# A change to a kernel

A Trainium2 kernel in raw Bass. Each change is traced through the code before it is run; then its result is given, and at the end why.

## The inputs

From the reference program:

~~~python
D_MODEL = 1024
BATCH = 1
SEQ = 256
DEPTH = 2
CHUNK = 64
D_MIX = D_MODEL
D_POOL = D_MIX // 2
POOL_WINDOWS = (2, 4, 8, 16)
N_POOL_GROUPS = len(POOL_WINDOWS)
POOL_GROUP = D_POOL // N_POOL_GROUPS
D_MLSTM = D_MIX - D_POOL
N_MLSTM_HEADS = 4
MLSTM_HEAD_DIM = D_MLSTM // N_MLSTM_HEADS
CONV_WIDTH = 4
D_IN = D_POOL + 4 * D_MLSTM + 2 * N_MLSTM_HEADS
D_FF_DENSE = ((8 * D_MODEL // 3 + 127) // 128) * 128
N_EXPERTS = 8
TOP_K = 2
D_FF_EXPERT = 7 * D_MODEL // 2
N_DENSE_LAYERS = (DEPTH + 1) // 2
N_MOE_LAYERS = DEPTH // 2
ALPHA = (2 * DEPTH) ** 0.25
BETA = (8 * DEPTH) ** -0.25
LN_EPS = 1e-5
kernel_name = "hybrid_pool_mlstm_moe_deepnorm"
_drawn_inputs = setup_inputs
def setup_inputs(seed: int = 0) -> dict:
    key = jax.random.key(seed)
    ks = jax.random.split(key, 24)
    f32 = jnp.float32
    H = N_MLSTM_HEADS
    nrm = lambda k, shape, scale: jax.random.normal(k, shape, f32) * scale
    x = nrm(ks[0], (BATCH, SEQ, D_MODEL), 1.0)
    w_in = nrm(ks[1], (DEPTH, D_MODEL, D_IN), D_MODEL ** -0.5)
    gate_bias0 = jnp.concatenate([jnp.zeros((H,), f32), jnp.linspace(3.0, 6.0, H, dtype=f32)])
    b_gates = gate_bias0[None, :] + nrm(ks[2], (DEPTH, 2 * H), 0.1)
    conv_w = nrm(ks[3], (DEPTH, CONV_WIDTH, 2 * D_MLSTM), CONV_WIDTH ** -0.5)
    conv_b = nrm(ks[4], (DEPTH, 2 * D_MLSTM), 0.02)
    pool_w = nrm(ks[5], (DEPTH, N_POOL_GROUPS, POOL_GROUP, POOL_GROUP), POOL_GROUP ** -0.5)
    pool_scale = 1.0 + nrm(ks[6], (DEPTH, D_POOL), 0.1)
    mlstm_g = 1.0 + nrm(ks[7], (DEPTH, D_MLSTM), 0.1)
    w_out = nrm(ks[8], (DEPTH, D_MIX, D_MODEL), BETA * D_MIX ** -0.5)
    ln1_g = 1.0 + nrm(ks[9], (DEPTH, D_MODEL), 0.05)
    ln1_b = nrm(ks[10], (DEPTH, D_MODEL), 0.02)
    ln2_g = 1.0 + nrm(ks[11], (DEPTH, D_MODEL), 0.05)
    ln2_b = nrm(ks[12], (DEPTH, D_MODEL), 0.02)
    wg_dense = nrm(ks[13], (N_DENSE_LAYERS, D_MODEL, D_FF_DENSE), D_MODEL ** -0.5)
    wu_dense = nrm(ks[14], (N_DENSE_LAYERS, D_MODEL, D_FF_DENSE), D_MODEL ** -0.5)
    wd_dense = nrm(ks[15], (N_DENSE_LAYERS, D_FF_DENSE, D_MODEL), BETA * D_FF_DENSE ** -0.5)
    w_router = nrm(ks[16], (N_MOE_LAYERS, D_MODEL, N_EXPERTS), D_MODEL ** -0.5)
    b_router = nrm(ks[17], (N_MOE_LAYERS, N_EXPERTS), 0.01)
    wg_exp = nrm(ks[18], (N_MOE_LAYERS, N_EXPERTS, D_MODEL, D_FF_EXPERT), D_MODEL ** -0.5)
    wu_exp = nrm(ks[19], (N_MOE_LAYERS, N_EXPERTS, D_MODEL, D_FF_EXPERT), D_MODEL ** -0.5)
    wd_exp = nrm(ks[20], (N_MOE_LAYERS, N_EXPERTS, D_FF_EXPERT, D_MODEL), BETA * D_FF_EXPERT ** -0.5)
    return {"x": x, "w_in": w_in, "b_gates": b_gates, "conv_w": conv_w, "conv_b": conv_b,
            "pool_w": pool_w, "pool_scale": pool_scale, "mlstm_g": mlstm_g, "w_out": w_out,
            "ln1_g": ln1_g, "ln1_b": ln1_b, "ln2_g": ln2_g, "ln2_b": ln2_b,
            "wg_dense": wg_dense, "wu_dense": wu_dense, "wd_dense": wd_dense,
            "w_router": w_router, "b_router": b_router,
            "wg_exp": wg_exp, "wu_exp": wu_exp, "wd_exp": wd_exp}
def setup_inputs(seed=0):
    import zlib
    import numpy as np
    out = dict(_drawn_inputs(seed))
    spreads = {}
    factors = {'conv_b': 8.0, 'b_router': 18.616}
    for name, (base, spread) in spreads.items():
        noise = np.random.default_rng([zlib.crc32(name.encode()), seed]).standard_normal(out[name].shape)
        drawn = base * np.exp(spread * noise) if base else spread * noise
        out[name] = __import__('jax').numpy.asarray(drawn.astype(out[name].dtype))
    for name, factor in factors.items():
        out[name] = (out[name] * factor).astype(out[name].dtype)
    return out
~~~

## The kernel

This version passes the check below. Parts that the changes do not touch are left out, as marked.

~~~python
from contextlib import ExitStack
import numpy as np
import concourse.bass as bass
from concourse import mybir
F32 = mybir.dt.float32
F32R = mybir.dt.float32r
I32 = mybir.dt.int32
ALU = mybir.AluOpType
ACT = mybir.ActivationFunctionType
AX_X = mybir.AxisListType.X
P = 128
T = 256
# ... lines 13 to 17 left out
HEADS = 4
DH = 128
GROUPS = 4
# ... lines 21 to 32 left out
EBLK = F_EXP // EXP_BLOCKS
# ... lines 34 to 39 left out
WIDE, NARROW = 128, 64
# ... lines 41 to 116 left out
    slot, use, before, times = {}, {}, {}, [0] * (RING + 4)
# ... lines 118 to 129 left out
C_LT = C_IOTA + P
C_INV = C_LT + E * E
C_CE = C_INV + GROUPS * 16
# ... lines 133 to 136 left out
C_END = C_SEL + HEADS * P
R_LN = {(1, "g"): 0, (1, "b"): 16, (2, "g"): 32, (2, "b"): 48}
R_CONVB, R_POOLS, R_MG, R_CONVW = 64, 80, 88, 96
class Steps:
    def __init__(self, eng, sem, base=0):
        self.eng, self.sem, self.base, self.n = eng, sem, base, 0
    def add(self, ins):
        ins.then_inc(self.sem, 1)
        self.n += 1
    def wait(self):
        self.eng.wait_ge(self.sem, self.base + self.n)
    def then(self, ins):
        self.add(ins)
        self.wait()
def build(nc, x, w_in, b_gates, conv_w, conv_b, pool_w, pool_scale, mlstm_g, w_out, ln1_g, ln1_b, ln2_g, ln2_b,
          wg_dense, wu_dense, wd_dense, w_router, b_router, wg_exp, wu_exp, wd_exp, consts, out):
    with ExitStack() as ctx:
        def sb(name, shape, dt=F32):
            return ctx.enter_context(nc.sbuf_tensor(name, shape, dt))
        def sem(name):
# ... lines 157 to 170 left out
        cst = sb("cst", [P, C_END])
# ... lines 172 to 186 left out
        arena = sb("arena", [P, ARENA])
# ... lines 188 to 194 left out
        def carve(shape, start=None):
            if start is not None:
                at[0] = start
            n = int(np.prod(shape))
# ... lines 199 to 205 left out
        ubuf = carve([GROUPS, 16 + T])
        h_norm = [arena[:, at[0] - GROUPS * (16 + T):][:, 0:D_MLSTM],
                  arena[:, HEADS * (T + P):HEADS * (T + P) + D_MLSTM]]
        POOL_CONVS = (2, 3)
        SILU_ORDER = (0, 1, 4, 5, 2, 6, 3, 7)
        DVE_CONVS = tuple(c for c in range(8) if c not in POOL_CONVS)
        acc_pool, prod_pool = ubuf[:, 0:2, 16:], ubuf[:, 2, 16:]
        ptmp = carve([2, 16 + T])
        conv_acc = shaped(arena[:, at[0] - 2 * (16 + T):at[0] - 2 * 16], [2, T])
        v_sb = carve([TT, HEADS, DH + 1])
        sigT = carve([HEADS, T])
        par_rows, par_rows2 = sigT[0:96, 0, 0:P], sigT[0:64, 1, 0:P]
        ln_old, ln_new = (shaped(arena[:, n:n + 2 * D], [2, D]) for n in (at[0] - 2 * D, 2048))
        ln_last = shaped(raw[:, MOE_UNIT0 % RAW, :], [2, D])
# ... lines 220 to 225 stand in the diff
        head_sel = parts[0:HEADS, 4096:4096 + HEADS * P]
        negm_hi, negm_lo = (parts[0:HEADS, 4096 + HEADS * P + n * T:][:, 0:T] for n in range(2))
        y_hi, y_lo = (shaped(parts[:, n * 2048:(n + 1) * 2048], [8, T]) for n in range(2))
        cols = sb("cols", [P, 2, TT, HEADS])
        guard = sb("guard", [P, TT, HEADS])
        rden = sb("rden", [P, TT, HEADS])
        hstats = sb("hstats", [P, TT, HEADS, 6])
        hmv = sb("hmv", [P, TT, HEADS, 2])
        hstd = sb("hstd", [P, TT, HEADS])
        hrstd = sb("hrstd", [P, TT, HEADS])
        dsg = carve([TT, FBLK], 2048)
        dh_hi, dh_lo = (shaped(parts[:, n * 2048:(n + 1) * 2048], [2, 4, T]) for n in range(2))
        xt_hi, xt_lo = (x[:].rearrange("p k t -> p (k t)").rearrange("p (t d) -> p t d", t=TT) for x in (x_hi, x_lo))
# ... lines 239 to 260 left out
        def on_side(shape):
            n = int(np.prod(shape))
# ... lines 263 to 292 left out
        psum = ctx.enter_context(nc.psum_tensor("bank", [P, 8, HALF], F32))
        bank = [psum[:, n, :] for n in range(8)]
        ident = cst[:, C_ID:C_ID + P]
        tri = cst[:, C_TRI:C_TRI + P]
        ones = cst[:, C_ONES:C_ONES + P]
        ones_t = cst[0:HEADS, C_ONES:C_ONES + T]
        iota = cst[:, C_IOTA:C_IOTA + P]
        eps_col = small[:, 1:2]
        landed = [sem(f"landed{n}") for n in range(RAW)]
        fetched = [sem(f"fetched{n}") for n in range(RING + 4)]
        x_in = [sem(f"x_in{t}") for t in range(TT)]
        ident_in, consts_in, par_in, gatew_in, gateb_in, poolw_in, router_in, ln_in, out_done = map(sem, (
            "ident_in", "consts_in", "par_in", "gatew_in", "gateb_in", "poolw_in", "router_in", "ln_in", "out_done"))
        hi_ready, lo_ready, hi_first, lo_first = map(sem, ("hi_ready", "lo_ready", "hi_first", "lo_first"))
        unit_done, chunk_done, par_turned, turned, dturn, gates_mm, cols_mm, bcast_mm, score_mm, pooly_mm, pv_mm, ht_mm, \
            logit_mm, pos_mm, first_mm, gather_a, gather_b, eturn_a, eturn_b, scat_mm, st_mm, tail_mm = map(sem, (
                "unit_done", "chunk_done", "par_turned", "turned", "dturn", "gates_mm", "cols_mm", "bcast_mm", "score_mm",
                "pooly_mm", "pv_mm", "ht_mm", "logit_mm", "pos_mm", "first_mm", "gather_a", "gather_b", "eturn_a",
# ... lines 311 to 321 stand in the diff
            acc_done, out_ready, steps, count_ready, pick_a, pick_b, pickc_ready, cur_ready, work_ready, order_ready, table_ready = map(sem, (
                "par_ready", "xf_dve", "xlo_ready", "absf_ready", "rows_ready", "conv_ready", "v_ready",
                "cols_ready", "arg_ready", "w_ready", "ypool_ready", "vones_ready", "hvar_ready", "h_ready",
                "ym_ready", "ylo_ready", "var_ready", "xhat_ready", "dh_ready", "dlo_ready", "logit_ready",
                "chosen_ready", "eh_ready", "elo_a", "xgn_ready", "xgfirst_ready", "xtlo_ready", "acc_done",
                "out_ready", "steps", "count_ready", "pick_a", "pick_b", "pickc_ready", "cur_ready", "work_ready",
                "order_ready", "table_ready"))
        small_ready, gatew_zero, gatew_ready, pool_steps, convp_ready, pool_ready, mask_ready, \
            tokens_ready = map(sem, ("small_ready", "gatew_zero", "gatew_ready", "pool_steps", "convp_ready",
                                    "pool_ready", "mask_ready", "tokens_ready"))
        sel_ready, xglo_first, res_ready, routgb_ready, routsum_mm = map(sem, (
            "sel_ready", "xglo_first", "res_ready", "routgb_ready", "routsum_mm"))
        ln_last_in, mean_ready, ysa_first, ysb_first, ysx_first, ysx_ready = map(sem, (
            "ln_last_in", "mean_ready", "ysa_first", "ysb_first", "ysx_first", "ysx_ready"))
        x_d = x.rearrange("b (t p) d -> p (b t) d", p=P)
        out_d = out.rearrange("b (t p) d -> p (b t) d", p=P)
        def par_col(name, layer, k):
            if name in R_LN:
                c = R_LN[name] + DK * layer + k
            elif name == "conv_b":
                c = R_CONVB + 8 * layer + k
            elif name == "pool_scale":
                c = R_POOLS + 4 * layer + k
            elif name == "mlstm_g":
                c = R_MG + 4 * layer + k
            else:
                c = R_CONVW + (layer * TAPS + name[1]) * 8 + k
            return par[:, c:c + 1]
        SUM_BANKS = [(0, 1), (4, 5)]
        TURN_BANKS = [(2, 3), (6, 7)]
# ... lines 352 to 362 left out
        POOL_BANKS = (5, 2)
# ... lines 364 to 371 left out
        def wide_bank(n, width, rows=P):
            return psum[0:rows, n:n + -(-width // HALF), :].rearrange("p a b -> p (a b)")[:, 0:width]
# ... lines 374 to 388 left out
        def expert_source(kind, b, half, e):
            if kind == "d":
                rows = wd_exp[0, e][EBLK * b + 2 * P * half:EBLK * b + 2 * P * (half + 1), :]
                return rows.rearrange("(k p) n -> p k n", p=P) if half == PLAIN else rows.rearrange("(p j) n -> p (j n)", j=2)
# ... lines 393 to 467 left out
        def _(sp):
            def load(n, src):
                k, c = src.shape[1], src.shape[2]
# ... lines 471 to 473 left out
                sp.dma_start(dst, src).then_inc(landed[n % RAW], 16)
            for n, (kind, half) in enumerate(MIXER_KINDS):
# ... lines 476 to 483 left out
                if n == SPLIT - 1:
                    sp.dma_start(cst[:, C_TRI:], consts[:, C_TRI:]).then_inc(consts_in, 16)
# ... lines 486 to 489 left out
                    for row, m, w in ((R_CONVB, 16, conv_b), (R_POOLS, 8, pool_scale), (R_MG, 8, mlstm_g)):
# ... lines 491 to 497 left out
            def fetch(s, kind, src, landed_at):
                dst = ring[s][:, 0:width_of(kind)]
                if len(src.shape) == 3:
                    dst = dst.rearrange("p (k n) -> p k n", n=src.shape[2])
                sp.dma_start(dst, src).then_inc(landed_at[0], 16)
# ... lines 503 to 555 left out
        def _(pool):
# ... lines 557 to 581 left out
            def pooling(l, groups):
                if 0 in groups:
                    pool.wait_ge(qk_ready, 8 * (l + 1))
                    pool.wait_ge(u_ready, GROUPS * l + 1)
                    st.then(g.memset(ptmp[:, :, 0:16], 0.0))
                for gr in groups:
                    pool.wait_ge(u_ready, GROUPS * l + gr + 1)
                    st.then(g.memset(ubuf[:, gr, 0:16], 0.0))
                    u = ubuf[:, gr, :]
                    src = u
                    if gr:
                        st.wait()
                    for step in range(gr + 1):
                        sh = 1 << step
# ... lines 596 to 605 stand in the diff
                for n, c in enumerate(POOL_CONVS):
                    pool.wait_ge(zqk_ready, 8 * l + c + 1)
                    if l == 0 and n == 0:
                        pool.wait_ge(par_ready, 2)
                    acc = acc_pool[:, n, :]
                    st.then(g.tensor_scalar(acc, zqk[:, c, 0:T], par_col(("conv_w", 0), l, c), None, ALU.mult))
                    for j in range(1, TAPS):
                        st.then(g.tensor_scalar(prod_pool, zqk[:, c, j:j + T], par_col(("conv_w", j), l, c), None,
                                                ALU.mult))
                        ins = g.tensor_tensor(acc, acc, prod_pool, ALU.add)
                        if j < TAPS - 1:
                            st.then(ins)
                        else:
                            ins.then_inc(convp_ready, 1)
# ... lines 620 to 627 left out
            for l in range(LAYERS):
# ... lines 629 to 634 left out
                if l + 1 < LAYERS:
# ... lines 636 to 638 left out
                    for k in range(DK):
                        for n, gb in enumerate("gb"):
                            g.tensor_scalar(rout_gb[:, k, n * E:(n + 1) * E], rout_w[:, k, :], par_col((NORM[3][0], gb), 1, k),
# ... lines 642 to 645 left out
                    pool.wait_ge(pooly_mm, 2)
                    pool.dma_start(pool_ws, pool_w[1].rearrange("g c d -> c g d")).then_inc(poolw_in, 16)
        @block.scalar
        def _(act):
# ... lines 650 to 652 left out
            def round_unit(s, o, kind, landed_at, free):
# ... lines 654 to 656 left out
                a.copy(high(o)[:, 0:w], ring[s][:, 0:w]).then_inc(hi_ready, 1)
# ... lines 658 to 661 left out
            def round_hi(n):
# ... lines 663 to 668 left out
                if n == 0:
                    a.copy(w_hi[:, 0, 0:UNIT // 2], raw[:, 0, 0:UNIT // 2]).then_inc(hi_first, 1)
                    a.copy(w_hi[:, 0, UNIT // 2:], raw[:, 0, UNIT // 2:]).then_inc(hi_ready, 1)
                else:
                    a.copy(w_hi[:, n % HIGH, :], raw[:, n % RAW, :]).then_inc(hi_ready, 1)
            def ahead():
                round_hi(at_unit[0])
                at_unit[0] += 1
# ... lines 677 to 679 left out
            def tile(s, t):
# ... lines 681 to 683 left out
                for k in range(DK // 2):
                    src = bank[TURN_BANKS[t][0]][:, k * P:(k + 1) * P]
                    if s == 0:
                        a.copy(xf[:, t, k, :], src).then_inc(xf_act, 1)
                    else:
                        norm, l = NORM[s]
                        a.activation(xf[:, t, k, :], src, ACT.Identity, bias=par_col((norm, "b"), l, k),
                                     scale=par_col((norm, "g"), l, k)).then_inc(xf_act, 1)
# ... lines 692 to 694 left out
            def x_high(s, t, n):
                act.wait_ge(*xf_event(s, t, n))
                a.copy(x_hi[:, 4 * n:4 * n + 4, t * P:(t + 1) * P], xf[:, t, 4 * n:4 * n + 4, :]) \
                    .then_inc(xhi_ready, 1)
            def mixer(l):
                for _ in range(3):
                    ahead()
                act.wait_ge(absf_ready, l + 1)
                a.activation(r_i, bank[6][0:HEADS, 0:T], ACT.Identity, bias=gate_b[0:HEADS, l:l + 1]) \
                    .then_inc(gate_i, 1)
                a.activation(r_l, r_l, ACT.Exp, scale=-1.0).then_inc(gate_e, 1)
# ... lines 706 to 709 left out
                def copies(kind, c0):
                    for c in range(4):
                        act.wait_ge(*chunk_event(l, kind, c))
                        a.copy(zqk[:, c0 + c, PAD:], bank[c][:, 0:T]).then_inc(zqk_ready, 1)
                def silu(c):
# ... lines 715 to 722 left out
                    a.activation(qkT[:, c, :], acc, ACT.Silu, bias=par_col("conv_b", l, c)) \
                        .then_inc(qk_ready, 1)
                ahead()
                copies("q", 0)
                if l == 0:
                    act.wait_ge(consts_in, 16)
                    a.copy(head_sel, cst[0:HEADS, C_SEL:C_SEL + HEADS * P]).then_inc(sel_ready, 1)
                if l:
                    act.wait_ge(tokens_ready, TT * 2)
                silu(0)
                silu(1)
                ahead()
                ahead()
                copies("k", 4)
                silu(4)
                silu(5)
                ahead()
                silu(2)
                silu(6)
# ... lines 742 to 749 stand in the diff
                for h in range(HEADS):
                    act.wait_ge(arg_ready, HEADS * l + h + 1)
                    a.activation(decay[:, h, :], decay[:, h, :], ACT.Exp).then_inc(decay_ready, 1)
                act.wait_ge(cols_ready, l + 1)
                a.activation(guard[:].rearrange("p t h -> p (t h)"), cols[:, 1].rearrange("p t h -> p (t h)"),
                             ACT.Exp, scale=-1.0).then_inc(guard_ready, 1)
                pool_input(GROUPS - 1)
                ahead()
                ahead()
# ... lines 759 to 765 stand in the diff
                    a.activation(sigT[:, c, :], bank[c][:, 0:T], ACT.Sigmoid).then_inc(sig_ready, 1)
# ... lines 767 to 773 stand in the diff
                    act.wait_ge(ym_ready, HEADS * (TT * l + t + 1))
                    y_round(Y_PARTS[2 + t])
                ahead()
            def dense():
                def silu(b, t):
                    act.wait_ge(*dense_event("g", b, t))
                    if b:
                        act.wait_ge(dturn, TT * b)
                    w = dense_chunks(b) * P
                    a.activation(dsg[:, t, 0:w], bank[GATE_BANKS[t]][:, 0:w], ACT.Silu).then_inc(dsilu, 1)
                def hidden_hi(b, t):
                    n = dense_chunks(b)
                    act.wait_ge(dturn, TT * b + t + 1)
                    if b >= 2:
                        act.wait_ge(unit_done, dense_unit("d", b - 2, 1) + 1)
                    a.copy(dh_hi[:, b % 2, 0:n, t * P:(t + 1) * P],
                           dense_turn_bank(b, t)[:, 0:n * P].rearrange("p (j c) -> p j c", c=P)).then_inc(dhi_ready, 1)
                for unit in DENSE_ORDER[:-2]:
                    kind, b, half = unit
                    ahead()
# ... lines 794 to 800 left out
            def norm(s):
                norm_std(s, 0)
                ahead()
# ... lines 804 to 806 left out
                ahead()
            def router_tile(t):
                for n in range(2):
                    act.wait_ge(turned, 2 * (TT * 3 + t) + n + 1)
                    a.copy(xf[:, t, 4 * n:4 * n + 4, :].rearrange("p k c -> p (k c)"), bank[TURN_BANKS[t][n]]) \
                        .then_inc(xf_act, 1)
            def router_norm():
                router_tile(0)
                norm_std(3, 0)
                ahead()
# ... lines 817 to 819 left out
                ahead()
            def token_high(t):
                act.wait_ge(tokens_ready, TT * 2 + t + 1)
                a.copy(xt_hi[:, t, :], tokens[:, t, :]).then_inc(xthi_ready, 1)
            for t in range(TT):
                tile(0, t)
                ahead()
            ahead()
# ... lines 828 to 836 left out
            for t in range(TT):
                a.activation(expo[:, t, :], logit[:, t, :], ACT.Exp, bias=top[:, t:t + 1]).then_inc(expo_ready, 1)
            ahead()
            def four(x, n):
                return x[:, 4 * n:4 * n + 4, :].rearrange("p k c -> p (k c)")
            def take_both(p, q):
# ... lines 843 to 845 left out
                a.copy(xg_hi[:, ks, :], hi[:, :, 0:P])
                a.copy(xg_lo[:, ks, :], lo[:, :, 0:P])
                a.copy(xg_n[:, ks, :], hi[:, :, P:]).then_inc(xg_ready, 1)
            def take_extra(j, n):
                act.wait_ge(gather_a, gathered_extra(j, n)[0])
                a.copy(four(xg_lo, n), bank[GATHER_BANKS[1]])
                a.copy(four(xg_hi, n), bank[GATHER_BANKS[0]]).then_inc(xg_ready, 1)
            def take_b():
                act.wait_ge(gather_b, 1)
                a.copy(xg_n.rearrange("p k c -> p (k c)"), bank[FIRST_B_BANK]).then_inc(xgn_first, 1)
# ... lines 856 to 860 left out
            def hidden_high(i):
                for n in range(4):
                    js = slice(4 * n, min(4 * n + 4, ECHUNKS))
                    act.wait_ge(eturn_a, 4 * i + n + 1)
                    a.copy(eh_hi[:, js, :].rearrange("p j c -> p (j c)"), bank[WORK_A + n][:, 0:(js.stop - js.start) * P]) \
# ... lines 866 to 869 left out
            def hidden_narrow(i):
                act.wait_ge(eturn_b, i + 1)
                a.copy(eh_n.rearrange("p (h c) t -> p h c t", h=2),
                       wide_bank(GATE_B, EHALF).rearrange("p (c h t) -> p h c t", h=2, t=NARROW)).then_inc(ehn_ready, 1)
            def experts():
                for n, (p, b, stream, kind, q) in enumerate(UNITS):
# ... lines 876 to 897 left out
                    if b == 0 and step == ("A", "d", DOWN_UNITS - 1):
                        act.wait_ge(unit_done, done(n))
                        a.copy(y_a, wide_bank(SUM_A, D)).then_inc(ysa_first, 1)
                    if b == 0 and step == ("B", "d", DOWN_UNITS - 1):
                        act.wait_ge(unit_done, done(n))
                        a.copy(y_b, bank[SUM_B]).then_inc(ysb_first, 1)
                    if b == 0 and step == STEP_SLOTS:
# ... lines 905 to 907 left out
                        a.copy(scat.rearrange("p a t -> p (a t)"), bank[GATHER_BANKS[0]]).then_inc(scat_ready, 1)
                    if b == EXP_BLOCKS - 1 and step in GATHER and not last:
                        take_both(p + 1, GATHER[step])
            def extra(j):
# ... lines 912 to 918 left out
                for u, (kind, b, q) in enumerate(EXTRA):
# ... lines 920 to 927 left out
                    if kind == "u" and q == GATE_UNITS - 1:
                        for n in range(4):
                            js = slice(4 * n, min(4 * n + 4, ECHUNKS))
                            act.wait_ge(eturn_a, j * FILLS + (PAIRS * FILLS + 4 * b + n + 1))
                            a.copy(eh_hi[:, js, :].rearrange("p j c -> p (j c)"),
                                   bank[WORK_A + n][:, 0:(js.stop - js.start) * P]).then_inc(ehi_a, 1)
                    if kind == "d" and b == 0 and q == DOWN_UNITS - 1:
                        act.wait_ge(unit_done, done_extra(j, u))
                        a.copy(y_x, wide_bank(SUM_A, D)).then_inc(ysx_first, 1)
                act.wait_ge(st_mm, i + 1)
                a.copy(scat_x, bank[GATHER_BANKS[0]][:, 0:T]).then_inc(scat_ready, 1)
            for n in range(2):
                act.wait_ge(first_mm, n + 1)
                a.copy(four(xg_hi, n), bank[FIRST_BANKS[n][0]]).then_inc(xg_ready, 1)
            act.wait_ge(first_mm, 3)
            a.copy(four(xg_lo, 0), bank[FIRST_BANKS[0][1]]).then_inc(xglo_first, 1)
# ... lines 944 to 955 left out
        def _(dve):
# ... lines 957 to 959 left out
            def subtract_unit(s, o, kind, rounded, free):
# ... lines 961 to 963 left out
                v.tensor_tensor(low(o)[:, 0:w], ring[s][:, 0:w], high(o)[:, 0:w].bitcast(F32), ALU.subtract) \
# ... lines 965 to 969 left out
            def subtract_lo(n):
# ... lines 971 to 973 left out
                if n == 0:
                    dve.wait_ge(hi_first, 1)
                    v.tensor_tensor(w_lo[:, 0, 0:UNIT // 2], raw[:, 0, 0:UNIT // 2],
                                    w_hi[:, 0, 0:UNIT // 2].bitcast(F32), ALU.subtract).then_inc(lo_first, 1)
                    dve.wait_ge(hi_ready, 1)
                    v.tensor_tensor(w_lo[:, 0, UNIT // 2:], raw[:, 0, UNIT // 2:],
                                    w_hi[:, 0, UNIT // 2:].bitcast(F32), ALU.subtract).then_inc(lo_ready, 1)
# ... lines 981 to 984 left out
                v.tensor_tensor(w_lo[:, n % SPLIT, :], raw[:, n % RAW, :], w_hi[:, n % HIGH, :].bitcast(F32),
                                ALU.subtract).then_inc(lo_ready, 1)
            def ahead():
                subtract_lo(at_unit[0])
                at_unit[0] += 1
            def tile(s, t):
# ... lines 991 to 993 left out
                for k in range(DK // 2, DK):
                    src = bank[TURN_BANKS[t][1]][:, (k - 4) * P:(k - 3) * P]
                    if s == 0:
                        v.tensor_copy(xf[:, t, k, :], src).then_inc(xf_dve, 1)
                    else:
                        norm, l = NORM[s]
                        v.tensor_scalar(xf[:, t, k, :], src, par_col((norm, "g"), l, k),
                                        par_col((norm, "b"), l, k), ALU.mult, ALU.add).then_inc(xf_dve, 1)
            def x_low(s, t):
                for n in range(2):
                    dve.wait_ge(xhi_ready, 2 * TT * s + 2 * t + n + 1)
                    at_x = (slice(None), slice(4 * n, 4 * n + 4), slice(t * P, (t + 1) * P))
                    v.tensor_tensor(x_lo[at_x], xf[:, t, 4 * n:4 * n + 4, :], x_hi[at_x].bitcast(F32),
                                    ALU.subtract).then_inc(xlo_ready, 1)
            def mixer(l):
                ahead()
                for t in range(TT):
# ... lines 1011 to 1015 left out
                    ahead()
# ... lines 1017 to 1027 left out
                st.then(v.scalar_tensor_tensor(out=r_f, in0=r_f, scalar=0.0, in1=r_l, op0=ALU.min,
                                               op1=ALU.subtract))
# ... lines 1030 to 1033 left out
                st.then(v.tensor_tensor(r_i, r_i, r_l, ALU.subtract))
                st.then(v.tensor_tensor_scan(r_m, ones_t, r_i, 0.0, ALU.mult, ALU.max))
                st.then(v.tensor_scalar(negm_hi, r_m, -1.0, None, ALU.mult))
                st.then(v.scalar_tensor_tensor(out=negm_lo, in0=r_m, scalar=-1.0, in1=negm_hi.bitcast(F32),
                                               op0=ALU.mult, op1=ALU.subtract))
# ... lines 1039 to 1044 left out
                ahead()
                def conv(c):
# ... lines 1047 to 1051 left out
                    st.then(v.tensor_scalar(acc, zqk[:, c, 0:T], par_col(("conv_w", 0), l, c), None, ALU.mult))
                    for j in range(1, TAPS):
                        ins = v.scalar_tensor_tensor(out=acc, in0=zqk[:, c, j:j + T],
                                                     scalar=par_col(("conv_w", j), l, c), in1=acc,
                                                     op0=ALU.mult, op1=ALU.add)
                        if j < TAPS - 1:
                            st.then(ins)
                        else:
                            ins.then_inc(conv_ready, 1)
                conv(0)
                conv(1)
                ahead()
                ahead()
                conv(4)
                conv(5)
                ahead()
                conv(6)
                conv(7)
                dve.wait_ge(cols_mm, l + 1)
                v.tensor_copy(cols[:].rearrange("p a t h -> p (a t h)"), bank[6][:, 0:4 * HEADS]) \
                    .then_inc(cols_ready, 1)
                dve.wait_ge(cols_ready, l + 1)
                dve.wait_ge(conv_ready, len(DVE_CONVS) * (l + 1))
                dve.wait_ge(convp_ready, 2 * (l + 1))
                for h in range(HEADS):
                    dve.wait_ge(bcast_mm, 2 * l + h // 2 + 1)
                    m = bank[(7, 4)[h // 2]][:, (h % 2) * T:(h % 2 + 1) * T]
                    st.add(v.tensor_scalar(decay[:, h, 0:T], m, cols[:, 0, 0, h:h + 1], 0.0, ALU.add, ALU.min))
# ... lines 1080 to 1086 stand in the diff
                    v.scalar_tensor_tensor(out=decay[:, h, :], in0=bank[SCORE_BANKS[h]][:, 0:T + P],
                                           scalar=QK_SCALE, in1=decay[:, h, :], op0=ALU.mult, op1=ALU.mult) \
                        .then_inc(w_ready, 1)
                ahead()
                dve.wait_ge(guard_ready, l + 1)
                dve.wait_ge(pv_mm, TT * (l + 1))
                rd = rden[:].rearrange("p t h -> p (t h)")
                most = HEADS - 1
                of_t = [bank[PV_BANKS[t]][:, 0:most * (DH + 1)].rearrange("p (h d) -> p h d", h=most)[:, :, DH]
                        for t in range(TT)]
                of_last = bank[4][:, 0:TT * (DH + 1)].rearrange("p (t d) -> p t d", t=TT)[:, :, DH]
                dens = [(rden[:, t, 0:most], guard[:, t, 0:most], of_t[t]) for t in range(TT)] \
                    + [(rden[:, :, most], guard[:, :, most], of_last)]
                for rd_, gd, den in dens:
                    st.add(v.tensor_tensor(rd_, den, gd, ALU.max))
                st.wait()
                for rd_, gd, den in dens:
# ... lines 1104 to 1118 stand in the diff
                    v.tensor_tensor(y_lo[at_y], yT[at_y], y_hi[at_y].bitcast(F32), ALU.subtract) \
                        .then_inc(ylo_ready, 1)
                def head_stats(t):
                    dve.wait_ge(pv_mm, TT * l + t + 1)
                    for h in range(HEADS):
                        st.add(v.tensor_scalar(h_norm[t][:, h * DH:(h + 1) * DH],
                                               head_sums(t, h)[:, 0:DH],
                                               rden[:, t, h:h + 1], None, ALU.mult))
                    st.wait()
                    for h in range(HEADS):
                        st.add(v.bn_stats(hstats[:, t, h, :], h_norm[t][:, h * DH:(h + 1) * DH]))
                    st.wait()
                    for h in range(HEADS):
                        ins = v.bn_aggr(hmv[:, t, h, :], hstats[:, t, h, :])
                        if h < HEADS - 1:
# ... lines 1134 to 1143 stand in the diff
                    st.then(v.reciprocal(hrstd[:, t, :], hstd[:, t, :]))
                    for h in range(HEADS):
# ... lines 1146 to 1155 stand in the diff
                    for h in range(HEADS):
                        v.scalar_tensor_tensor(out=yT[:, GROUPS + h, t * P:(t + 1) * P],
                                               in0=bank[PV_BANKS[t]][:, h * P:(h + 1) * P],
                                               scalar=par_col("mlstm_g", l, h),
                                               in1=sigT[:, h, t * P:(t + 1) * P],
                                               op0=ALU.mult, op1=ALU.mult).then_inc(ym_ready, 1)
                y_low(2)
                ahead()
                y_low(3)
            def residual_half(s, t, n):
                c = slice(n * HALF, (n + 1) * HALF)
                dve.wait_ge(*sum_event(s, t, n))
                st.then(v.scalar_tensor_tensor(out=work[:, t, c], in0=tokens[:, t, c], scalar=ALPHA,
                                               in1=bank[SUM_BANKS[t][n]][:, :], op0=ALU.mult, op1=ALU.add))
                st.add(v.bn_stats(stats[:, t, n, :], work[:, t, c]))
            def normalise(s, t):
# ... lines 1172 to 1176 left out
                v.tensor_scalar(work[:, t, :], work[:, t, :], mv[:, t, 0:1], rstd[:, t, 1:2],
                                ALU.subtract, ALU.mult).then_inc(xhat_ready, 1)
            def dense():
# ... lines 1180 to 1185 left out
                def hidden_lo(b, t):
# ... lines 1187 to 1189 left out
                    v.tensor_tensor(dh_lo[at_h], dense_turn_bank(b, t)[:, 0:n * P].rearrange("p (j c) -> p j c", c=P),
                                    dh_hi[at_h].bitcast(F32), ALU.subtract).then_inc(dlo_ready, 1)
                for unit in DENSE_ORDER[:-2]:
                    kind, b, half = unit
                    ahead()
# ... lines 1195 to 1203 left out
            def norm(s):
                if s > 1:
                    dve.wait_ge(tokens_ready, TT * (s - 1))
                for t in range(TT):
# ... lines 1208 to 1210 left out
                    ahead()
# ... lines 1212 to 1219 left out
            def token_low(t):
                dve.wait_ge(xthi_ready, t + 1)
                v.tensor_tensor(xt_lo[:, t, :], tokens[:, t, :], xt_hi[:, t, :].bitcast(F32),
                                ALU.subtract).then_inc(xtlo_ready, 1)
            for t in range(TT):
                tile(0, t)
                x_low(0, t)
                ahead()
# ... lines 1228 to 1247 left out
            def row_scaled(t):
                dve.wait_ge(ln_in, 32 * 3)
                st.add(v.scalar_tensor_tensor(out=tokens[:, t, :], in0=work[:, t, :], scalar=mv[:, t, 0:1],
                                              in1=ln_rows[3][:, 0, :], op0=ALU.subtract, op1=ALU.mult))
# ... lines 1252 to 1266 left out
            ahead()
# ... lines 1268 to 1286 left out
            lt = cst[:, C_LT:C_LT + E * E].rearrange("p (e j) -> p e j", e=E)
# ... lines 1288 to 1300 left out
            st.add(v.tensor_copy(vals[:, 2 * TT, :], cst[:, C_CE:C_CE + E]))
# ... lines 1302 to 1326 left out
            def item_order():
# ... lines 1328 to 1330 left out
                st.then(v.tensor_tensor(key, count, cst[:, C_BIG:C_BIG + E], ALU.add))
# ... lines 1332 to 1336 left out
                st.then(v.tensor_tensor(sel, each(place, E), cst[:, C_RANK:C_RANK + E].unsqueeze(2)
                                        .to_broadcast([P, E, E]), ALU.is_equal))
                st.then(v.tensor_tensor(above, sel, each(cst[:, C_CE:C_CE + E], E), ALU.mult))
# ... lines 1340 to 1342 left out
            def combine_weights():
                dve.wait_ge(expo_ready, 2)
# ... lines 1345 to 1350 left out
            def item_tables(u):
# ... lines 1352 to 1362 left out
                elif u == TABLE_STEPS[3]:
                    st.add(v.memset(item_tab[:, MAX_ITEMS, :], -1.0))
                    st.add(v.tensor_copy(oval, item_tab[:, 0:E, :].rearrange("p k c -> p c k")))
                    st.then(v.tensor_tensor(flag, held, cst[:, C_CAP:C_CAP + E], ALU.is_gt))
                elif u == TABLE_STEPS[4]:
                    st.add(v.tensor_reduce(n_over_f, flag, AX_X, ALU.add))
                    st.add(v.tensor_tensor(oval[:, 0:TT, :], oval[:, 0:TT, :], each(cst[:, C_CAP:C_CAP + E], TT),
                                           ALU.subtract))
                    st.then(v.tensor_tensor_scan(frank, cst[:, C_ONES:C_ONES + E], flag, 0.0, ALU.mult, ALU.add))
# ... lines 1372 to 1412 left out
            def hidden_low(ready):
                for n in range(4):
                    js = slice(4 * n, min(4 * n + 4, ECHUNKS))
                    dve.wait_ge(ehi_a, ready + n + 1)
                    v.tensor_tensor(eh_lo[:, js, :].rearrange("p j c -> p (j c)"),
                                    bank[WORK_A + n][:, 0:(js.stop - js.start) * P],
                                    eh_hi[:, js, :].rearrange("p j c -> p (j c)").bitcast(F32),
                                    ALU.subtract).then_inc(elo_a, 1)
# ... lines 1421 to 1425 left out
            def experts():
                for n, (p, b, stream, kind, q) in enumerate(UNITS):
# ... lines 1428 to 1442 left out
                    if b == EXP_BLOCKS - 1 and step == ("A", "d", DOWN_UNITS - 1):
                        dve.wait_ge(unit_done, done(n))
                        dve.wait_ge(ysa_first, p + 1)
                        v.tensor_tensor(y_a, y_a, wide_bank(SUM_A, D), ALU.add).then_inc(ysa_ready, 1)
                    if b == EXP_BLOCKS - 1 and step == ("B", "d", DOWN_UNITS - 1):
                        dve.wait_ge(unit_done, done(n))
                        dve.wait_ge(ysb_first, p + 1)
                        v.tensor_tensor(y_b, y_b, bank[SUM_B], ALU.add).then_inc(ysb_ready, 1)
# ... lines 1451 to 1485 left out
            ahead()
            ahead()
# ... lines 1488 to 1500 left out
            def scale(t):
                dve.wait_ge(std_ready, TT * 3 + t + 1)
                st.then(v.reciprocal(rstd[:, t, 1:2], rstd[:, t, 0:1]))
            def result(t, n):
                c = slice(n * HALF, (n + 1) * HALF)
                st.then(v.scalar_tensor_tensor(out=work[:, t, c], in0=bank[TAIL_BANKS[2 * t + n]], scalar=mv[:, t, 0:1],
                                               in1=ln_last[:, 0, c], op0=ALU.subtract, op1=ALU.mult))
# ... lines 1508 to 1515 left out
            for t in range(TT):
                scale(t)
# ... lines 1518 to 1520 left out
        def _(pe):
# ... lines 1522 to 1540 left out
            def turn(s, t):
# ... lines 1542 to 1545 left out
                src = tokens if s == 0 else work
                for k in range(DK):
                    if s == 3 and k % 4 == 0:
                        pe.wait_ge(res_ready, 2 * t + k // 4 + 1)
                    last = tr(bank[TURN_BANKS[t][k // 4]][:, (k % 4) * P:(k % 4 + 1) * P],
                              src[:, t, k * P:(k + 1) * P], ident)
# ... lines 1552 to 1558 left out
            def mixer(l):
# ... lines 1560 to 1624 left out
                last.then_inc(cols_mm, 1)
# ... lines 1626 to 1633 left out
                chunks("o", 0, lambda c: (u_ready, GROUPS * l + c + 1), range(0, 2))
# ... lines 1635 to 1642 left out
                chunks("o", 0, lambda c: (u_ready, GROUPS * l + c + 1), range(2, 4))
                pe.wait_ge(w_ready, HEADS * (l + 1))
                wts = [[(decay[:, h, 0:P], 0)] for h in range(HEADS)], \
                      [[(decay[:, h, P:T], 0), (decay[:, h, T:T + P], 1)] for h in range(HEADS)]
                pe.wait_ge(vones_ready, l + 1)
                for t in range(TT):
                    for h in range(HEADS):
                        for w, s in wts[t][h]:
                            last = mm(head_sums(t, h), w, v_sb[:, s, h, :], start=s == 0, stop=s == t)
                    last.then_inc(pv_mm, 1)
                pe.wait_ge(poolw_in, 16 * (l + 1))
                def pool_maps(n):
                    for g in range(2):
                        pe.wait_ge(pool_ready, GROUPS * l + 2 * n + g + 1)
                        last = mm(bank[POOL_BANKS[n]][:, g * T:(g + 1) * T], pool_ws[:, 2 * n + g, :],
                                  ubuf[:, 2 * n + g, 16:], start=True, stop=True)
# ... lines 1659 to 1665 stand in the diff
                        for kk in range(2):
                            y = (slice(None), 2 * q + kk, slice(t * P, (t + 1) * P))
                            r = (slice(None), kk, slice(half * HALF, (half + 1) * HALF))
                            last = product(bank[SUM_BANKS[t][half]][:, :], (y_hi[y], y_lo[y]),
                                           (w[0][r], w[1][r]), q == 0 and kk == 0, q == 3 and kk == 1)
                        if (t, half) == (TT - 1, 1):
                            last.then_inc(unit_done, 1)
                        elif q == 3:
                            last.then_inc(chunk_done, 1)
                        if (t, q, half) == (1, 2, 0):
                            turn(2 * l + 1, 0)
                        elif l and (t, q, half) == (1, 3, 0):
                            logits(0, range(DK))
                            router_sums()
# ... lines 1680 to 1687 stand in the diff
                    pe.wait_ge(h_ready, HEADS * (TT * l + t + 1))
                    for h in range(HEADS):
                        last = tr(bank[PV_BANKS[t]][:, h * P:(h + 1) * P], h_norm[t][:, h * DH:(h + 1) * DH], ident)
                    last.then_inc(ht_mm, 1)
                pe.wait_ge(ylo_ready, 4 * l + 2)
                for t in range(TT):
                    for q in range(1, 4):
                        if t == 0:
                            arrived(mixer_unit(l, "w", q))
                        if q == 2:
                            pe.wait_ge(ylo_ready, 4 * l + 3 + t)
                        project(q, t)
            def dense():
# ... lines 1701 to 1832 left out
            def scatter_narrow(q, psum):
                t, n = divmod(q, 2)
                rows = slice(n * NARROW, (n + 1) * NARROW)
                return mm(psum, scat[rows, 1, t * P:(t + 1) * P], y_b[rows, :], start=False, stop=True)
# ... lines 1837 to 1882 left out
            def start_phase(p, b, stream, kind):
                i = EXP_BLOCKS * p + b
                if (stream, kind) == ("A", "g"):
# ... lines 1886 to 1890 left out
                    elif b == 0:
                        pe.wait_ge(xg_ready, gathered(p, 3)[1])
                        pe.wait_ge(xgn_ready, taken_narrow(p, 3))
                        pe.wait_ge(ysa_ready, p)
                    else:
                        pe.wait_ge(scat_ready, p + 1)
# ... lines 1897 to 1915 left out
            def experts():
                for n, (p, b, stream, kind, q) in enumerate(UNITS[:-4]):
# ... lines 1918 to 1928 left out
                    if (p, b) == (PAIRS - 1, EXP_BLOCKS - 1) and step == ("B", "u", GATE_UNITS - 1):
                        pe.wait_ge(acc_done, 4 * (PAIRS - 1))
                        pe.wait_ge(ysa_ready, PAIRS)
# ... lines 1932 to 1938 left out
                    if b == 0 and p and step in SCATTER:
                        if 0 in SCATTER[step]:
                            pe.wait_ge(scat_ready, p)
                            pe.wait_ge(ysb_ready, p)
# ... lines 1943 to 1966 left out
            def extra(j):
# ... lines 1968 to 1987 left out
                pe.wait_ge(scat_ready, i + 1)
# ... lines 1989 to 1995 left out
            pe.wait_ge(xthi_ready, TT)
# ... lines 1997 to 2005 left out
            pe.wait_ge(ysb_ready, PAIRS)
# ... lines 2007 to 2011 left out
                    scatter_narrow(q, bank[TAIL_BANKS[q]])
                with pe.Fori(0, MAX_OVER) as j:
                    with pe.If(j < n_over):
                        extra(j)
                for q in range(4):
                    scatter_tokens(q)
                    scatter_wide(q, bank[TAIL_BANKS[q]], start=False)
                    scatter_narrow(q, bank[TAIL_BANKS[q]]).then_inc(tail_mm, 1)
def constant_table():
    c = np.zeros((P, C_END), np.float32)
    c[:, C_ID:C_ID + P] = np.eye(P)
    c[:, C_TRI:C_TRI + P] = np.triu(np.ones((P, P)), 1)
    c[:, C_ONES:C_ONES + T] = 1.0
# ... lines 2025 to 2031 stand in the diff
    c[:, C_BIG] = 1000.0
    for h in range(HEADS):
        c[h, C_SEL + h * P:C_SEL + (h + 1) * P] = 1.0
    return c
_INS = ["x", "w_in", "b_gates", "conv_w", "conv_b", "pool_w", "pool_scale", "mlstm_g", "w_out", "ln1_g", "ln1_b",
        "ln2_g", "ln2_b", "wg_dense", "wu_dense", "wd_dense", "w_router", "b_router", "wg_exp", "wu_exp", "wd_exp"]
def kernel(**inputs):
    import concourse.bacc as bacc
    from concourse.bass_utils import run_bass_kernel_spmd
    nc = bacc.Bacc("TRN2", target_bir_lowering=False, num_devices=1, dynamic_dma_scratch_size=8192)
    arrays, args = {}, []
    for name in _INS:
        a = np.ascontiguousarray(inputs[name])
# ... lines 2045 to 2053 left out
~~~

## The check

Each version is built for the chip and then run in the instruction-level simulator with its race detector on. The run must end, and the outputs must be finite and agree with the reference within bounds. A version can fail by a data race, a semaphore race, a deadlock, NaN or inf, wrong values, a read of memory that it has not written, or a refusal by the build. The simulator fills memory that was never written with NaN and refuses most reads of bytes that still belong to an earlier tile.

## Change 1, to the kernel above

~~~diff
--- before.py
+++ after.py
@@ -220,6 +220,7 @@
         ln_mid = shaped(arena[:, ARENA - 2 * D:ARENA], [2, D])
         ln_rows = {1: ln_old, 2: ln_mid, 3: ln_new}
         rows = carve([4, T])
+        u_raw = rows
         qkT = carve([8, T])
         yT = qkT
         r_i, r_f, r_l, r_m = (rows[0:HEADS, n, :] for n in range(4))
@@ -311,11 +312,11 @@
                 "eturn_b", "scat_mm", "st_mm", "tail_mm"))
         xf_act, xhi_ready, gate_i, gate_e, gate_l, zqk_ready, qk_ready, u_ready, sig_ready, decay_ready, \
             guard_ready, hstd_ready, yhi_ready, std_ready, dsilu, dhi_ready, esilu, ehi_a, ehn_ready, xg_ready, xgn_first, \
-            expo_ready, ysa_ready, ysb_ready, xthi_ready, scat_ready = map(sem, (
+            expo_ready, ysa_ready, ysb_ready, xthi_ready, scat_ready, u_copied = map(sem, (
                 "xf_act", "xhi_ready", "gate_i", "gate_e", "gate_l", "zqk_ready", "qk_ready", "u_ready",
                 "sig_ready", "decay_ready", "guard_ready", "hstd_ready", "yhi_ready", "std_ready", "dsilu",
                 "dhi_ready", "esilu", "ehi_a", "ehn_ready", "xg_ready", "xgn_first", "expo_ready", "ysa_ready",
-                "ysb_ready", "xthi_ready", "scat_ready"))
+                "ysb_ready", "xthi_ready", "scat_ready", "u_copied"))
         par_ready, xf_dve, xlo_ready, absf_ready, rows_ready, conv_ready, v_ready, cols_ready, arg_ready, w_ready, \
             ypool_ready, vones_ready, hvar_ready, h_ready, ym_ready, ylo_ready, var_ready, xhat_ready, dh_ready, \
             dlo_ready, logit_ready, chosen_ready, eh_ready, elo_a, xgn_ready, xgfirst_ready, xtlo_ready, \
@@ -596,10 +597,9 @@
                         dst = ptmp[:, step % 2, :]
                         st.then(g.tensor_tensor(dst[:, 16:], src[:, 16:], src[:, 16 - sh:16 + T - sh], ALU.add))
                         src = dst
-                    st.add(g.tensor_tensor(src[:, 16:32], src[:, 16:32], cst[:, C_INV + 16 * gr:C_INV + 16 * gr + 16],
-                                           ALU.mult))
-                    st.then(g.tensor_scalar(src[:, 32:], src[:, 32:], 1.0 / (2 << gr), None, ALU.mult))
-                    g.tensor_tensor(u[:, 16:], src[:, 16:], u[:, 16:], ALU.subtract).then_inc(pool_ready, 1)
+                    st.then(g.tensor_tensor(src[:, 16:32], src[:, 16:32], cst[:, C_INV + 16 * gr:C_INV + 16 * gr + 16],
+                                            ALU.mult))
+                    g.tensor_tensor(u[:, 16:], src[:, 16:], u_raw[:, gr, :], ALU.subtract).then_inc(pool_ready, 1)
                     pool.wait_ge(pool_ready, GROUPS * l + gr + 1)
             def convs(l):
                 pool.wait_ge(absf_ready, l + 1)
@@ -742,8 +742,10 @@
                 silu(3)
                 def pool_input(c):
                     act.wait_ge(*chunk_event(l, "p", c))
-                    a.copy(ubuf[:, c, 16:], bank[c][:, 0:T]).then_inc(u_ready, 1)
+                    a.copy(u_raw[:, c, :], bank[c][:, 0:T]).then_inc(u_copied, 1)
+                    a.activation(ubuf[:, c, 16:], bank[c][:, 0:T], ACT.Copy, scale=1.0 / (2 << c)).then_inc(u_ready, 1)
                 act.wait_ge(qk_ready, 8 * l + 7)
+                act.wait_ge(cols_mm, l + 1)
                 for c in range(GROUPS - 1):
                     pool_input(c)
                 silu(7)
@@ -759,7 +761,13 @@
                 ahead()
                 def y_round(at_y):
                     a.copy(y_hi[at_y], yT[at_y]).then_inc(yhi_ready, 1)
-                act.wait_ge(ypool_ready, 2 * l + 1)
+                def pooled(n):
+                    act.wait_ge(pooly_mm, 2 * l + n + 1)
+                    for g in range(2):
+                        a.activation(yT[:, 2 * n + g, :], bank[POOL_BANKS[n]][:, g * T:(g + 1) * T], ACT.Identity,
+                                     scale=par_col("pool_scale", l, 2 * n + g)).then_inc(ypool_ready, 1)
+                    act.wait_ge(ypool_ready, 4 * l + 2 * n + 2)
+                pooled(0)
                 y_round(Y_PARTS[0])
                 for c in range(HEADS):
                     act.wait_ge(*chunk_event(l, "o", c))
@@ -767,7 +775,7 @@
                 for t in range(TT):
                     act.wait_ge(hvar_ready, TT * l + t + 1)
                     a.activation(hstd[:, t, :], hmv[:, t, :, 1], ACT.Sqrt, bias=eps_col).then_inc(hstd_ready, 1)
-                act.wait_ge(ypool_ready, 2 * l + 2)
+                pooled(1)
                 y_round(Y_PARTS[1])
                 ahead()
                 for t in range(TT):
@@ -1080,7 +1088,6 @@
                     v.tensor_scalar(decay[:, h, T:T + P], m[:, P:T], cols[:, 0, 1, h:h + 1], 0.0, ALU.add,
                                     ALU.min).then_inc(arg_ready, 1)
                 ahead()
-                ahead()
                 dve.wait_ge(mask_ready, 2 * (l + 1))
                 for h in range(HEADS):
                     dve.wait_ge(score_mm, HEADS * l + h + 1)
@@ -1104,15 +1111,6 @@
                     st.add(v.scalar_tensor_tensor(out=rd_, in0=den, scalar=-1.0, in1=rd_, op0=ALU.mult, op1=ALU.max))
                 st.wait()
                 st.then(v.reciprocal(rd, rd))
-                def pooled(n):
-                    dve.wait_ge(pooly_mm, 2 * l + n + 1)
-                    for g in range(2):
-                        ins = v.tensor_scalar(yT[:, 2 * n + g, :], bank[POOL_BANKS[n]][:, g * T:(g + 1) * T],
-                                              par_col("pool_scale", l, 2 * n + g), None, ALU.mult)
-                        if g == 0:
-                            st.add(ins)
-                        else:
-                            ins.then_inc(ypool_ready, 1)
                 def y_low(n):
                     dve.wait_ge(yhi_ready, 4 * l + n + 1)
                     at_y = Y_PARTS[n]
@@ -1134,10 +1132,12 @@
                             st.add(ins)
                         else:
                             ins.then_inc(hvar_ready, 1)
-                pooled(0)
+                dve.wait_ge(pooly_mm, 2 * l + 1)
                 head_stats(0)
                 y_low(0)
                 head_stats(1)
+                ahead()
+                ahead()
                 for t in range(TT):
                     dve.wait_ge(hstd_ready, TT * l + t + 1)
                     dve.wait_ge(hvar_ready, TT * l + t + 1)
@@ -1146,10 +1146,7 @@
                         v.tensor_scalar(h_norm[t][:, h * DH:(h + 1) * DH], h_norm[t][:, h * DH:(h + 1) * DH],
                                         hmv[:, t, h, 0:1], hrstd[:, t, h:h + 1], ALU.subtract, ALU.mult) \
                             .then_inc(h_ready, 1)
-                    if t == 0:
-                        pooled(1)
                 y_low(1)
-                ahead()
                 dve.wait_ge(sig_ready, HEADS * (l + 1))
                 for t in range(TT):
                     dve.wait_ge(ht_mm, TT * l + t + 1)
@@ -1659,7 +1656,7 @@
                     last.then_inc(pooly_mm, 1)
                 pool_maps(0)
                 chunks("o", 1)
-                pe.wait_ge(sig_ready, HEADS * (l + 1))
+                pe.wait_ge(sig_ready, HEADS * l + 2)
                 def project(q, t):
                     w = parts_of(mixer_unit(l, "w", q), D)
                     for half in range(2):
@@ -1680,8 +1677,9 @@
                 pe.wait_ge(ylo_ready, 4 * l + 1)
                 arrived(mixer_unit(l, "w", 0))
                 project(0, 0)
+                pe.wait_ge(sig_ready, HEADS * (l + 1))
                 pool_maps(1)
-                pe.wait_ge(ypool_ready, 2 * l + 1)
+                pe.wait_ge(ypool_ready, 4 * l + 2)
                 pe.wait_ge(hvar_ready, TT * (l + 1))
                 project(0, 1)
                 for t in range(TT):
@@ -2025,7 +2023,7 @@
     c[:, C_IOTA:C_IOTA + P] = np.arange(P)
     c[:, C_LT:C_LT + E * E] = np.tril(np.ones((E, E)), -1).reshape(-1)
     for g in range(GROUPS):
-        c[:, C_INV + 16 * g:C_INV + 16 * g + 16] = 1.0 / np.minimum(np.arange(16) + 1, 2 << g)
+        c[:, C_INV + 16 * g:C_INV + 16 * g + 16] = (2 << g) / np.minimum(np.arange(16) + 1, 2 << g)
     c[:, C_CE:C_CE + E] = np.arange(E)
     c[:, C_RANK:C_RANK + E] = ITEM_RANK
     c[:, C_CAP:C_CAP + E] = ITEM_CAP
~~~

### Trace

1. Hunks in order.
 - `u_raw = rows`: names the `[4, T]` carve after `sigT`, all 128 partitions.
 - `u_copied`: one name added to both sides of the `map(sem, ...)`.
 - Pool `pooling`: the 16-column multiply gains a wait, the `1.0 / (2 << gr)` scaling goes, and the subtract reads `u_raw[:, gr, :]`.
 - ACT `pool_input`: two reads of `bank[c]`, into `u_raw` and scaled into `ubuf`; new wait on `cols_mm`.
 - ACT `pooled(n)`: moved from DVE; writes `yT` from banks 5 and 2; `ypool_ready` becomes four per layer.
 - DVE: one `ahead()` leaves before the mask wait, `pooled` goes, a bare `pooly_mm` wait stays, and two `ahead()` stand after `head_stats(1)` with the one after `y_low(1)` gone.
 - PE: `sig_ready` split into `HEADS * l + 2` and `HEADS * (l + 1)`; `ypool_ready` wait becomes `4 * l + 2`.
 - Host table: `C_INV` becomes `(2 << g) / min(...)`.

2. Arithmetic. For group c, `ubuf` holds u/w with w = 2<<c, a power of two, so the scaling is exact. For gr 0, step 0 adds columns 16.. and 15..270, giving (u[t]+u[t-1])/2; column 16 gives u[0]/2, and the factor 2/1 restores u[0]. For gr 3 four doublings give the sum of 16 over 16; at t = 4 the factor 16/5 gives sum/5, and at t = 15 the factor is 1. From column 32 the mean needs no correction. The subtract takes raw u. The values match the old formula, and the padding is zero in either scale.

3. Does Pool read `u_raw` before it is written? Pool waits `u_ready`, incremented only by the second ACT instruction; `u_copied` is waited on by nobody. The Trainium skill (PSUM page) states that the ScalarE queue is strict FIFO. Both instructions run on that one datapath, copy first, each streaming 256 elements, so the increment on the second instruction's completion comes after the copy. The pair shares no destination. The ordering rests on FIFO plus a full instruction behind the copy, not on the unused semaphore.

4. Is `rows` free when ACT writes it? `r_i`, `r_f`, `r_l`, `r_m` are partitions 0 to 3 of groups 0 to 3, so `u_raw[:, 0, :]` overwrites `r_i`. DVE derives `negm_hi/lo` into `parts` before the convs. PE turns the rows into `cols` and raises `cols_mm`; the new `act.wait_ge(cols_mm, l + 1)` stands before the first `pool_input`. Later consumers printed read `cols` and `guard`, not rows. Lines 1039–1044 and 1560–1624 are left out; no printed line reads rows after `cols_mm`.

5. Can that wait deadlock? ACT has not yet issued `silu(7)`. The PE waits on `u_ready` that are printed, `chunks("o", 0, ...)`, follow `last.then_inc(cols_mm, 1)`. DVE waits on `cols_mm` only after `conv(7)`, and finishes rows before `conv(0)`. Whether a hidden PE line before `cols_mm` needs the eighth `qk_ready` cannot be seen; nothing printed suggests it.

6. Rows across layers. Layer 1 writes `r_i` after `absf_ready` 2. Pool's layer 0 read of `u_raw[:, 3]` precedes `pool_ready` 4, then PE `pool_maps(1)`, `pooly_mm` 2, ACT `pooled(1)`, `yhi_ready`, and DVE `y_low(1)`. DVE and PE both pass that point before layer 1. Dense buffers carved over the arena come after the same chain. Closed.

7. `ubuf` aliases. `acc_pool` and `prod_pool` lie in groups 0 to 2; ACT waits `qk_ready` 8l+7, which covers `silu(2)` and `silu(3)`. `h_norm[0]` covers flat columns 0..511, that is group 0 and group 1 up to its column 239; group 2 begins at 544. DVE keeps `dve.wait_ge(pooly_mm, 2 * l + 1)` before `head_stats(0)`, so both maps have been read. The wait hidden inside the removed `pooled(0)` is thus preserved.

8. Counts for `ypool_ready`: l=0, n=0 brings 2, n=1 brings 4; l=1 brings 6 and 8. ACT waits 4l+2n+2 = 2, 4, 6, 8, and PE waits 2, 6. One engine increments, in order. `y_round` then reads `yT` after a true semaphore wait, and DVE `y_low` follows `yhi_ready`.

9. Does ACT writing `yT` (= `qkT`) early hurt the score matmuls? The scores feed `w_ready`, on which PE waits before pv; pv precedes `pool_maps(0)` in PE order, and matmuls complete in program order, so `pooly_mm` 2l+1 covers the last reads of `qkT`. The operands of `pooled` are a PSUM input, an SBUF fp32 output and a `[P, 1]` scale: legal on ScalarE. `ACT.Copy` with an immediate scale is likewise func(scale * in).

10. PSUM banks. `project(0, 0)` uses banks 0 and 1; `sig_ready` 4l+2 means sigmoids c=0 and 1 have read them. `pool_maps(1)` writes bank 2, so it needs sigmoid c=2: `pe.wait_ge(sig_ready, HEADS * (l + 1))` stands directly above. `project(0, 1)` writes banks 4 and 5: bank 5 is freed by `ypool_ready` 4l+2, bank 4 by `hvar_ready`. `turn` at (1, 2, 0) writes banks 2 and 3; PE has by then waited `ylo_ready` 4l+2, which follows ACT's `pooled(1)`. `bank[c]` in `pool_input` is released by `u_ready`, carried by the second read. No pair is left unordered.

11. Does the moved `ahead()` starve anything? Two removed, two added, so the unit total holds. DVE reaches the `yhi_ready` wait one unit behind the old position. PE's pv and `pool_maps(0)` come before `chunks("o", 1)`, so the `pooly_mm` that DVE awaits needs no second o unit. The two new units need ACT's highs, which the three `ahead()` calls before `pooled(0)` make; ACT then passes `pooled(0)`, sigmoids, `hstd` (needs `hvar_ready`, already raised), then `pooled(1)`, which needs PE `project(0, 0)` with w unit 0. By the printed DVE calls (two at the start, then nine in the mixer), ten units come before w and the eleventh is w0, done in the `w_ready` stretch. PE can then finish w unit 0 without further DVE work: beyond `sig_ready` and the `pool_ready` waits of `pool_maps(1)`, `project(0, 1)` needs `hvar_ready` and `ypool_ready` only. So slots free for the delayed units. RAW, HIGH and SPLIT are not printed, nor is `MIXER_KINDS`; the count holds unless those rings are very shallow.

12. Parameters and constants. `par_col("pool_scale")` sits in rows 80..95, the same 96-row block as `conv_b`, which ACT already used in `silu`. Pool's `cst` read keeps its place. `small` and `eps_col` are untouched.

13. Weighing. No certain fault was met. The riskiest new access is ACT's write of `u_raw` over the gate rows, closed by `act.wait_ge(cols_mm, l + 1)`; next is PE's early `project(0, 0)`, closed by `sig_ready` 4l+2 and the full wait before `pool_maps(1)`. The remaining doubt is a deadlock through unseen PE lines or ring depths. The forecast is a pass.

Verdict before the run: it passes the check (chance of passing: 84 in 100).

### Result

The version passed the check. It also gave the right result on a Trainium2 chip.

## Why change 1 passed

A near version failed with a data race:

~~~text
RaceCondition: Single-core race (core 0)
WRITE(arena) without proper synchronization with prior op READ(arena) which is PE instruction #458, but this WRITE is only synchronized with PE instructions through #457.
Prior Instruction I-6692 :  PE Matmult wait:S[pool_ready]>=1 out=[dt.float32@bank_set+2560:[[4096, 128], [1, 256]]] in=[dt.float32@arena_set+2088:[[9429, 128], [1, 256]], dt.float32@side_set+704:[[1216, 128], [1, 128]]] start_tensor_calc=True stop_tensor_calc=True tile_size=(128, 128) tile_position=(0, 0) 
[cut]
~~~

From that version to this one:

~~~diff
--- before.py
+++ after.py
@@ -1133,4 +1133,5 @@
                         else:
                             ins.then_inc(hvar_ready, 1)
+                dve.wait_ge(pooly_mm, 2 * l + 1)
                 head_stats(0)
                 y_low(0)
~~~

The change moves `pooled` from DVE to ACT, and with it goes the `dve.wait_ge(pooly_mm, 2 * l + 1)` at the head of DVE's `pooled(0)`. That wait had a second duty: `h_norm[0]` overlays `ubuf`, so DVE must not write normalised heads until PE has read groups 0 and 1. The version keeps a bare `dve.wait_ge(pooly_mm, 2 * l + 1)` before `head_stats(0)`.

The near version lacks exactly that line. Its message names a PE matmul with `wait:S[pool_ready]>=1`, output offset 2560 = 5 × 512 (bank 5, `POOL_BANKS[0]`), and 256 elements read from arena offset 2088: `pool_maps(0)`, g = 0, reading `ubuf[:, 0, 16:]`. So `ubuf` and `h_norm[0]` start at 2072, and head 0 covers 2072 to 2199, which overlaps the read (2088 to 2343) from 2088 on. The writer is cut; it is likely `head_stats(0)`'s `tensor_scalar`. The edge only through #457 is likely DVE's earlier `dve.wait_ge(pv_mm, TT * (l + 1))`, since all of pv precedes `pool_maps(0)` on PE.

The deciding rule, from the code and the message: a write over another engine's operand needs a wait on an increment that follows that read. The architecture page agrees that engines synchronise only through semaphores. The near version on a chip: not run.

The trace in hindsight. The forecast was right. Step 7 decided it: it found the `h_norm[0]` overlay and the retained `pooly_mm` wait, which the near run confirms, though step 13 ranked the gate rows riskier. Step 12 is false: "rows 80..95" for `pool_scale`; `R_POOLS` is 80 and `4 * layer + k` ends at 87, with `mlstm_g` in 88 to 95. Step 10's "No pair is left unordered" went beyond the print, since `PV_BANKS` and `SCORE_BANKS` are left out. Step 11's "ten units come before w" is a guess about unprinted `MIXER_KINDS`. Steps 4 and 5 rest partly on left-out PE lines; step 3 infers completion order from FIFO. The pass settles the deadlock doubt of steps 5 and 11 for the simulated schedule, and the chip run returned right values.

To carry over. When a block moves to another engine, list every wait that leaves the old engine and check whether later writes there, such as into a buffer overlaying another engine's operand, relied on it.
